# A change to a kernel

A Trainium2 kernel in Tile. Each change is traced through the code before it is run; then its result is given, and at the end why.

## The inputs

From the reference program:

~~~python
D_MODEL = 2048
BATCH = 1
SEQ = 256
DEPTH = 1
CHUNK = 64
Q_BLOCK = 128
EPS = 1e-6
MLA_HEADS = 8
MLA_Q_RANK = 512
MLA_KV_RANK = 512
MLA_NOPE = 128
MLA_ROPE = 64
MLA_V = 128
ROPE_THETA = 10000.0
MLA_WIDTH = MLA_HEADS * MLA_V
GLA_HEADS = 4
GLA_DK = 128
GLA_DV = 256
GLA_GATE_RANK = 16
GLA_GATE_NORMALIZER = 16.0
GLA_KEY = GLA_HEADS * GLA_DK
GLA_VAL = GLA_HEADS * GLA_DV
D_FF = 5632
N_MOD = 9
IN_SPLITS = (MLA_Q_RANK, MLA_KV_RANK, MLA_ROPE,
             GLA_KEY, GLA_KEY, GLA_VAL,
             GLA_GATE_RANK, GLA_VAL,
             D_MODEL, D_MODEL)
D_IN = sum(IN_SPLITS)
kernel_name = 'hybrid_mla_gla_macaron_adaln'
~~~

The reference program's inputs, by name, type and shape:

~~~text
x: float32 [1, 256, 2048]
c: float32 [1, 2048]
positions: int32 [1, 256]
w_ada: float32 [1, 2048, 18432]
b_ada: float32 [1, 18432]
g_ffn1: float32 [1, 2048]
w1_a: float32 [1, 2048, 5632]
w3_a: float32 [1, 2048, 5632]
w2_a: float32 [1, 5632, 2048]
g_mix: float32 [1, 2048]
w_in: float32 [1, 2048, 8272]
g_q_lat: float32 [1, 512]
w_uq: float32 [1, 512, 1536]
g_qn: float32 [1, 128]
g_qr: float32 [1, 64]
g_kv_lat: float32 [1, 512]
w_ukv: float32 [1, 512, 2048]
g_kn: float32 [1, 128]
g_kr: float32 [1, 64]
w_gk_up: float32 [1, 16, 512]
b_gk: float32 [1, 512]
g_gla: float32 [1, 256]
w_proj_a: float32 [1, 1024, 2048]
w_proj_b: float32 [1, 1024, 2048]
w_out: float32 [1, 2048, 2048]
g_ffn2: float32 [1, 2048]
w1_b: float32 [1, 2048, 5632]
w3_b: float32 [1, 2048, 5632]
w2_b: float32 [1, 5632, 2048]
g_final: float32 [1, 2048]
~~~

## The kernel

This version passes the check below. Parts that the changes do not touch are left out, as marked.

~~~python
import math
from contextlib import ExitStack, nullcontext
import numpy as np
import concourse.bass as bass
import concourse.tile as tile
from concourse import mybir
from concourse._compat import with_exitstack
F32 = mybir.dt.float32
F32R = mybir.dt.float32r
I32 = mybir.dt.int32
AF = mybir.ActivationFunctionType
ALU = mybir.AluOpType
AX = mybir.AxisListType
PSUM = bass.MemoryType.PSUM
P = 128
D = 2048
S = 256
TB = 2
KT = D // P
DFF = 5632
NC_FF = DFF // 512
H = 8
EPS = 1e-6
NEG = -3.0e38
MAGIC = 1.5 * 2.0 ** 23
# ... lines 26 to 28 left out
R_GQR, R_GKR, R_GGLA, R_FREQ = 0, 64, 128, 384
NPRO = 6
GROUPS = (1, 5, 10)
STARTS = [sum(GROUPS[:g]) for g in range(len(GROUPS))]
EVERY = [(c, wi) for c in range(NPRO) for wi in range(2)]
FRONT = [[], EVERY[-4:], EVERY[:4]]
def opening_order():
    slots = []
    for gi, (k0, nk) in enumerate(zip(STARTS, GROUPS)):
        by_row = nk - 2 if gi == len(GROUPS) - 1 else nk
        last = FRONT[gi + 1] if gi + 1 < len(GROUPS) else []
        slots += [(gi, *e, k0 + k) for k in range(by_row) for e in FRONT[gi]]
        slots += [(gi, *e, k0 + k) for e in FRONT[gi] for k in range(by_row, nk)]
        slots += [(gi, *e, k0 + k) for e in EVERY if e not in FRONT[gi] + last for k in range(nk)]
        slots += [(gi, *e, k0 + k) for e in last for k in range(nk)]
    return [slots[q:q + 4] for q in range(0, len(slots), 4)]
@with_exitstack
def layer_kernel(ctx: ExitStack, tc: tile.TileContext, a: dict):
    nc = tc.nc
    PE, ACT, DVE, POOL, SP = nc.tensor, nc.scalar, nc.vector, nc.gpsimd, nc.sync
    const = ctx.enter_context(tc.tile_pool(name="const", bufs=1))
    wk = ctx.enter_context(tc.tile_pool(name="wk", bufs=2, reuse_waits="tile"))
    raws = ctx.enter_context(tc.tile_pool(name="raws", bufs=3, reuse_waits="tile"))
    hl = ctx.enter_context(tc.tile_pool(name="hl", bufs=6, reuse_waits="tile"))
    hTp = ctx.enter_context(tc.tile_pool(name="hTp", bufs=1, reuse_waits="tile"))
    psA = ctx.enter_context(tc.tile_pool(name="psA", bufs=2, space=PSUM, reuse_waits="tile"))
    psB = ctx.enter_context(tc.tile_pool(name="psB", bufs=4, space=PSUM, reuse_waits="tile"))
    def bank(name):
        return psB.tile([P, 512], F32, tag="bank", name=name)
    def acc_tile(name):
        return psA.tile([P, TB, 512], F32, tag="acc", name=name)
    def wkA(name):
        return wk.tile([P, 1024], F32, tag="wA", name=name)
    def wkB(name):
        return wk.tile([P, 1024], F32, tag="wB", name=name)
    x_sb = const.tile([P, TB, D], F32, name="x_sb")
    small = const.tile([P, 604], F32, name="small")
    cT, ident, cols, tri, strict, ind = (small[:, 0:16], small[:, 16:144], small[:, 144:346], small[:, 346:474],
                                         small[:, 474:602], small[:, 602:604])
    mhalf = const.tile([P, 16], F32, name="mhalf")
    POOL.memset(mhalf, -0.5)
    mod = const.tile([P, 144], F32, name="mod")
    rows = const.tile([P, 160], F32, name="rows")
    posi = const.tile([P, TB], I32, name="posi")
    ab = [const.tile([P, 2 * KT], F32, name=f"ab{i}") for i in range(3)]
    def rstd_of(dst, ss, n, width):
        t = wk.tile([P, 16], F32, tag="st", name="var", bufs=4)
        DVE.tensor_scalar(t[:, :width], ss, scalar1=1.0 / n, scalar2=EPS, op0=ALU.mult, op1=ALU.add)
        POOL.tensor_tensor(dst, t[:, :width], mhalf[:, :width], op=ALU.pow)
    def load_unit(ap, width=2048, pool=None):
        raw = pool() if pool else raws.tile([P, 2048], F32, tag="raw", name="raw")
        SP.dma_start(raw[:, :width], ap)
        return raw
    last_cast = [None]
    def split_raw(raw, src_cols, n):
# ... lines 84 to 86 left out
        while k * n < src_cols:
            w = min(per * n, src_cols - k * n)
            wh = hl.tile([P, 1024], F32R, tag="wh", name="wh")
            wl = hl.tile([P, 1024], F32R, tag="wl", name="wl")
            src = raw[:, k * n:k * n + w]
            last_cast[0] = ACT.copy(wh[:, :w], src)
            DVE.tensor_tensor(wl[:, :w], src, wh[:, :w].bitcast(F32), op=ALU.subtract)
# ... lines 94 to 97 left out
    def unit_parts(ap, nkt, n):
        return split_raw(load_unit(ap, nkt * n), nkt * n, n)
    def mm3(out, xh, xl, wh, wl, start, stop):
        PE.matmul(out, xh, wh, start=start, stop=False)
        PE.matmul(out, xh, wl, start=False, stop=False)
        PE.matmul(out, xl, wh, start=False, stop=stop)
    rate = [0.0, 0.0]
    def gemm(acc, units, n=512, tbm=None, mid=None, hook=None):
        total = sum(u[1] for u in units)
        tbm = tbm or (0, 0)
        i = 0
        held = []
        def run(tb, parts, i, xs, k0):
            for j, (wh, wl) in enumerate(parts):
                xh, xl = xs(k0 + j, tb)
                out = acc[tb][:, :n] if isinstance(acc, list) else acc[:, tb, :n]
                mm3(out, xh, xl, wh, wl, start=(i + j == 0), stop=(i + j == total - 1))
        for ui, (ap, nkt, k0, xs) in enumerate(units):
            if hook and ui in hook:
                hook[ui]()
            parts = unit_parts(ap, nkt, n)
            if tbm[0] <= ui < tbm[1]:
                held.append((parts, i, xs, k0))
                run(0, *held[-1])
                if ui == tbm[1] - 1:
                    if mid:
                        mid()
                    for h in held:
                        run(1, *h)
            else:
                for j, part in enumerate(parts):
                    if hook and j > 0 and ui + j / nkt in hook:
                        hook[ui + j / nkt]()
                    for tb in range(TB):
                        run(tb, [part], i + j, xs, k0 + j)
            i += nkt
            rate[1] += rate[0]
            while rate[1] >= 1.0:
                fill(1)
                rate[1] -= 1.0
        if hook and len(units) in hook:
            hook[len(units)]()
    ada_q = []
    ada_done = set()
    def ada_unit(c_bc, j, kt, pool=None):
        ada_done.add((j, kt))
        raw = load_unit(a["w_ada"][j, kt], pool=pool)
        dst = mod[:, j * 16 + kt:j * 16 + kt + 1]
        DVE.scalar_tensor_tensor(out=raw, in0=raw, scalar=1.0, in1=c_bc, op0=ALU.mult,
                                 op1=ALU.mult, accum_out=dst)
    def fill(k):
        while k > 0 and ada_q:
            ada_q.pop(0)()
            k -= 1
    def need(j, kt):
        while (j, kt) not in ada_done:
            fill(1)
    def q_ada(c_bc, j):
        for kt in range(KT):
            ada_q.append(lambda kt=kt: ada_unit(c_bc, j, kt))
    warm = []
    pacc = []
    def keep_warm(n):
        for _ in range(n):
            tc.keep_in_program_order(PE.matmul(warm[0], warm[1], warm[1], start=True, stop=True))
    def load_c(pool, first=False):
        c_bc = pool.tile([P, D], F32, tag="cbc", name="c_bc")
        if not first:
            ACT.dma_start(c_bc, a["c"].to_broadcast([P, D]))
            ACT.activation(c_bc, c_bc, AF.Silu)
            return c_bc
        SP.dma_start(small[:, 0:144], a["small"][:, 0:144])
        ones = hl.tile([P, 1024], F32, tag="wh", name="ones")[:, :P]
        POOL.memset(ones, 1.0)
        warm.extend([pacc[0][:, 0, 0:P], ones])
        ACT.activation(mod[:, 0:16], mhalf, AF.Silu)
        sT = wk.tile([P, 16], F32, tag="st", name="silu_c", bufs=4)
        ACT.activation(sT, cT, AF.Silu)
        keep_warm(6)
        for kg in range(4):
            ps = bank("c_ps")
            for k in range(4):
                tc.keep_in_program_order(
                    PE.transpose(ps[:, k * P:(k + 1) * P], sT[:, kg * 4 + k:kg * 4 + k + 1].broadcast_to([P, P]), ident))
            ACT.copy(c_bc[:, kg * 512:(kg + 1) * 512], ps)
        keep_warm(12)
        return c_bc
    def mod_cols(i, lo, hi, c_g):
        sh, sc = 3 * i * 16, (3 * i + 1) * 16
        need(3 * i, hi - 1)
        need(3 * i + 1, hi - 1)
        t = wk.tile([P, 16], F32, tag="st", name="modt", bufs=4)
        w = hi - lo
        DVE.tensor_tensor(ab[i][:, KT + lo:KT + hi], mod[:, sh + lo:sh + hi],
                          cols[:, C_BADA + sh + lo:C_BADA + sh + hi], op=ALU.add)
        DVE.tensor_tensor(t[:, :w], mod[:, sc + lo:sc + hi],
                          cols[:, C_BADA + sc + lo:C_BADA + sc + hi], op=ALU.add)
        DVE.scalar_tensor_tensor(out=ab[i][:, lo:hi], in0=t[:, :w], scalar=1.0,
                                 in1=cols[:, c_g + lo:c_g + hi], op0=ALU.add, op1=ALU.mult)
    def gate_rows(pool, i, scale, name):
        j = 3 * i + 2
        g = pool.tile([P, D], F32, tag="ring", name=name)
        have = set()
        def cols_of(kg):
            if kg not in have:
                have.add(kg)
                need(j, kg * 4 + 3)
                col = wk.tile([P, 16], F32, tag="st", name="gcol", bufs=4)
                k0 = j * 16 + kg * 4
                DVE.tensor_tensor(col[:, 0:4], mod[:, k0:k0 + 4],
                                  cols[:, C_BADA + k0:C_BADA + k0 + 4], op=ALU.add)
                if scale != 1.0:
                    DVE.tensor_scalar(col[:, 0:4], col[:, 0:4], scalar1=scale, scalar2=None, op0=ALU.mult)
                ps = bank("gate_ps")
                PE.transpose(ps[:4, :P], col[:, 0:4], ident)
                row = wk.tile([4, P], F32, tag="grow", name="gate_row", bufs=1)
                ACT.copy(row, ps[:4, :P])
                dst = a["scratch"][i, kg * 512:(kg + 1) * 512]
                POOL.dma_start(dst.rearrange("(k n) -> k n", k=4), row)
                POOL.dma_start(g[:, kg * 512:(kg + 1) * 512],
                               dst.rearrange("(o n) -> o n", o=1).to_broadcast([P, 512]))
            return g[:, kg * 512:(kg + 1) * 512]
        return cols_of
    ss_t = const.tile([P, TB, 4], F32, name="ss_t")
    rs_t = const.tile([P, TB], F32, name="rs_t")
    def sumsq_chunk(tb, n, eng=ACT, early=False):
        j = hl.tile([P, 1024], F32, tag="wl", name="junk") if early else wkA("junk")
        xv, acc = x_sb[:, tb, n * 512:(n + 1) * 512], ss_t[:, tb, n:n + 1]
        if eng is ACT:
            ACT.activation(j[:, :512], xv, AF.Square, accum_out=acc)
        else:
            DVE.scalar_tensor_tensor(out=j[:, :512], in0=xv, scalar=1.0, in1=xv, op0=ALU.mult,
                                     op1=ALU.mult, accum_out=acc)
    def finish_rstd(tb):
        t = wk.tile([P, 16], F32, tag="st", name="ssum", bufs=4)
        DVE.tensor_reduce(t[:, 0:1], ss_t[:, tb, 0:3], axis=AX.X, op=ALU.add)
        DVE.tensor_scalar(t[:, 1:2], t[:, 0:1], scalar1=1.0 / D, scalar2=EPS, op0=ALU.mult, op1=ALU.add)
        DVE.tensor_scalar(t[:, 2:3], ss_t[:, tb, 3:4], scalar1=1.0 / D, scalar2=t[:, 1:2],
                          op0=ALU.mult, op1=ALU.add)
        POOL.tensor_tensor(rs_t[:, tb:tb + 1], t[:, 2:3], mhalf[:, 0:1], op=ALU.pow)
    def new_hT_tb(tb):
        return (hTp.tile([P, KT, P], F32R, tag=f"hTh{tb}", name="hTh"),
                hTp.tile([P, KT, P], F32R, tag=f"hTl{tb}", name="hTl"))
    def next_hT(i):
        hT = []
        def then(tb):
            hT.append(new_hT_tb(tb))
            for kg in range(4):
                with tc.high_priority() if kg == 0 else nullcontext():
                    norm_T(hT, i, tb, kg * 4, 4)
        return hT, then
    def new_hT():
        return [new_hT_tb(tb) for tb in range(TB)]
    def xs_of(hT):
        return lambda k, tb: (hT[tb][0][:, k, :], hT[tb][1][:, k, :])
    def norm_T(hT, i, tb, k0, nk):
        mod_T(hT, i, tb, k0, nk, xn_T(tb, k0, nk))
    last_xn = [None]
    def xn_T(tb, k0, nk, in_order=False):
        w = nk * P
        xn = wkA("xn")
        last_xn[0] = ACT.mul(xn[:, :w], x_sb[:, tb, k0 * P:k0 * P + w], rs_t[:, tb:tb + 1])
        ps = bank("xT")
        for k in range(nk):
            t = PE.transpose(ps[:, k * P:(k + 1) * P], xn[:, k * P:(k + 1) * P], ident)
            if in_order:
                tc.keep_in_program_order(t)
        return ps
    def mod_T(hT, i, tb, k0, nk, ps, early=False):
        w = nk * P
        hf = wkB("hf")
        for k in range(nk):
            kt = k0 + k
            o, s_ = hf[:, k * P:(k + 1) * P], ps[:, k * P:(k + 1) * P]
            if k % 2 == 0 and not early:
                DVE.tensor_scalar(o, s_, scalar1=ab[i][:, kt:kt + 1],
                                  scalar2=ab[i][:, KT + kt:KT + kt + 1], op0=ALU.mult, op1=ALU.add)
            else:
                ACT.activation(o, s_, AF.Identity, scale=ab[i][:, kt:kt + 1],
                               bias=ab[i][:, KT + kt:KT + kt + 1])
        hi = hT[tb][0][:, k0:k0 + nk, :]
        lo = hT[tb][1][:, k0:k0 + nk, :]
        hv = hf[:, :w].rearrange("p (k t) -> p k t", k=nk)
        ACT.copy(hi, hv)
        DVE.tensor_tensor(lo, hv, hi.bitcast(F32), op=ALU.subtract)
    def ffn_act(acc1, acc3):
        s = wkA("silu")
        sv = s.rearrange("p (t n) -> p t n", t=TB)
        ACT.activation(sv, acc1, AF.Silu)
        g = wkB("gact")
        DVE.tensor_tensor(g.rearrange("p (t n) -> p t n", t=TB), acc3, sv, op=ALU.mult)
        return g
    def ffn_gT(g, ring, name):
        gT = ring.tile([P, 2, 4, S], F32R, tag="ring", name=name)
# ... lines 292 to 302 left out
    def resid(acc, g, n, tbs, tail=False, then=None):
        with tc.high_priority() if tail and n == 3 else nullcontext():
            resid_ops(acc, g, n, tbs, tail)
        if tail and n == 3:
            for tb in tbs:
                then(tb)
    def resid_ops(acc, g, n, tbs, tail):
        nt = len(tbs)
        t = wkA("res")
        tv = t[:, :nt * 512].rearrange("p (t n) -> p t n", t=nt)
        av = acc[tbs[0]].unsqueeze(1) if nt == 1 else acc
        DVE.tensor_tensor(tv, av, g(n).unsqueeze(1).broadcast_to([P, nt, 512]), op=ALU.mult)
        xv = x_sb[:, tbs[0]:tbs[0] + nt, n * 512:(n + 1) * 512]
        DVE.tensor_tensor(xv, xv, tv, op=ALU.add)
        for tb in tbs if tail else ():
            sumsq_chunk(tb, n)
            if n == 3:
                finish_rstd(tb)
    def add_product(units, g, n, tail, then, tbm, hook=None):
        g(n)
        if tail and n == 3:
            y = [bank("y0"), bank("y1")]
            gemm(y, units, tbm=tbm, mid=lambda: resid(y, g, n, [0], True, then))
            resid(y, g, n, [1], True, then)
        else:
            y = acc_tile("y")
            gemm(y, units, hook=hook)
            resid(y, g, n, [0, 1], tail)
    def ffn_down(w2, chunks, gTs, flush, g, tail, after=None, then=None):
        def xs_g(i):
            return lambda k, tb: (gTs[i][:, 0, k, tb * P:(tb + 1) * P],
                                  gTs[i][:, 1, k, tb * P:(tb + 1) * P])
        for n in range(4):
            add_product([(w2[c, n], 4, 0, xs_g(i)) for i, c in enumerate(chunks)], g, n, tail, then,
                        (len(chunks) - 3, len(chunks)), hook={2: flush} if n == 0 else None)
            if after:
                after(n)
    def up_units(w, c, xs):
        return [(w[kg, c], 4, kg * 4, xs) for kg in range(4)]
    def ffn_up(w1, w3, chunks, ring, xs, first=False):
        gTs, late = [], []
        def flush():
            while late:
                gTs.append(ffn_gT(late.pop(0), ring, "gT"))
        for c in chunks:
            a1 = acc_tile("a1")
            gemm(a1, up_units(w1, c, xs), tbm=(0, 3) if first and c == chunks[0] else None)
            flush()
            a3 = acc_tile("a3")
            gemm(a3, up_units(w3, c, xs))
            late.append(ffn_act(a1, a3))
        return gTs, flush
    ADA_END = 5
    RATE = 0.75
    with tc.tile_pool(name="f1", bufs=1, reuse_waits="tile") as f1, \
            tc.tile_pool(name="f1r", bufs=7, reuse_waits="tile") as f1r:
        raws_of = opening_order()
        last_group = len(GROUPS) - 1
        late, gTs, todo, g_of, silu_of, sums = [], [], [], {}, {}, {}
        n_raw = [0]
        def ramp_raw():
            n_raw[0] += 1
            n = n_raw[0]
            ring = (n % 5 in (2, 4) if n < 10 else n % 4 == 0) and not late and not gTs
            return (f1r.tile([P, 2048], F32, tag="ring", name="raw") if ring else
                    raws.tile([P, 2048], F32, tag="raw", name="raw"))
        pacc.extend([acc_tile("pacc"), acc_tile("pacc")])
        c_bc = load_c(f1, True)
        for kt in range(KT):
            for j in (1, 0):
                ada_q.append(lambda kt=kt, j=j: ada_unit(c_bc, j, kt, ramp_raw))
        n_ada = len(ada_q)
        for j in (2, 3, 4, 5):
            q_ada(c_bc, j)
        n_all = len(ada_q)
        fill(1)
        for tb in range(TB):
            SP.dma_start(x_sb[:, tb, :], a["x"][tb])
        fill(1)
        SP.dma_start(small[:, 144:604], a["small"][:, 144:604])
        hT = new_hT()
        xs = xs_of(hT)
        early = (2, 3, 5, 6, 7, 9, 10, 12)
        marks = [(len(early) - 1, early[-1]), (25, n_ada), (len(raws_of), n_ada + ADA_END)]
        def target(r):
            if r < len(early):
                return early[r]
            for (r0, n0), (r1, n1) in zip(marks, marks[1:]):
                if r <= r1:
                    return n0 + (n1 - n0) * (r - r0) // (r1 - r0)
        xnT, hfs, lows = {}, {}, []
        h_rows = [(k, 1) for k in range(6)] + [(k, 2) for k in range(6, KT, 2)]
        def x_block(tb, k0):
            ps = xn_T(tb, k0, 4, True)
            for k in range(4):
                xnT[k0 + k, tb] = ps[:, k * P:(k + 1) * P]
            return ps
        def keep_x(tb, k0, ps):
            ACT.copy(x_sb[:, tb, k0 * P:(k0 + 4) * P], ps)
            for k in range(4):
                xnT.pop((k0 + k, tb))
        def h_tiles(known):
            while h_rows:
                k0, n = h_rows[0]
                if any((j, k) not in (known if n > 1 else ada_done) for j in range(2) for k in range(k0, k0 + n)):
                    return
                h_rows.pop(0)
                mod_cols(0, k0, k0 + n, C_GF1)
                hf = wkB("hf") if k0 else hl.tile([P, 1024], F32, tag="wh", name="hf")
                hf = hf[:, :TB * n * P].rearrange("p (t k n) -> p t k n", t=TB, k=n)
                for k in range(n):
                    scale, bias = ab[0][:, k0 + k:k0 + k + 1], ab[0][:, KT + k0 + k:KT + k0 + k + 1]
                    if (k0 + k, 0) in xnT:
                        for tb in range(TB):
                            with tc.issue_after(last_xn[0].ins):
                                ACT.activation(hf[:, tb, k], xnT[k0 + k, tb], AF.Identity, scale=scale, bias=bias)
                    else:
                        with tc.issue_after(last_cast[0].ins) if n > 1 else nullcontext():
                            ACT.activation(hf[:, :, k], x_sb[:, :, (k0 + k) * P:(k0 + k + 1) * P], AF.Identity,
                                           scale=scale, bias=bias)
                hfs[k0] = hf
                if k0 >= GROUPS[0]:
                    high_tiles(k0, n, hf)
        def high_tiles(k0, n, hf):
            for tb in range(TB):
                ACT.copy(hT[tb][0][:, k0:k0 + n, :], hf[:, tb])
            lows.append((k0, n, hf))
        def low_tiles():
            while lows:
                k0, n, hf = lows.pop(0)
                for tb in range(TB):
                    DVE.tensor_tensor(hT[tb][1][:, k0:k0 + n, :], hf[:, tb],
                                      hT[tb][0][:, k0:k0 + n, :].bitcast(F32), op=ALU.subtract)
        def pieces(acc):
            if isinstance(acc, list):
                return [(acc[tb].unsqueeze(1), slice(tb, tb + 1)) for tb in range(TB)]
            return [(acc, slice(0, TB))]
        def add_up(r, gi, e):
            c, wi = e
            acc = pacc[slot_of[e]]
            if c not in sums:
                sums[c] = [f1r.tile([P, 2, TB, 512], F32, tag="ring", name=f"sum{c}"), set()]
            dst, have = sums[c]
            if wi in have:
                for p, ts in pieces(acc):
                    DVE.tensor_tensor(dst[:, wi, ts], p, dst[:, wi, ts], op=ALU.add)
                return
            have.add(wi)
            def copies():
                for p, ts in pieces(acc):
                    ACT.copy(dst[:, wi, ts], p)
            if gi:
                todo.append((r + 1, copies))
            else:
                copies()
        def silu(c):
            silu_of[c] = wkA("silu")
            ACT.activation(silu_of[c], sums[c][0][:, 0].rearrange("p t n -> p (t n)"), AF.Silu)
        def glu(c):
            g_of[c] = wkB("gact")
            DVE.tensor_tensor(g_of[c], sums[c][0][:, 1].rearrange("p t n -> p (t n)"), silu_of.pop(c), op=ALU.mult)
        def finished(r, gi, e):
            if gi < last_group and e in FRONT[gi + 1] and e in FRONT_OPEN:
                return
            add_up(r, gi, e)
            free_slots.append(slot_of.pop(e))
            if gi == last_group:
                c, wi = e
                todo.append((r + 1, lambda: glu(c) if wi else silu(c)))
                if wi:
                    late.append(c)
                    if c < NPRO - 1:
                        todo.append((r + 3, lambda: gTs.append(ffn_gT(g_of.pop(c), f1r, "gT"))))
        def do_todo(upto):
            with tc.issue_after(last_cast[0].ins):
                for t in [t for t in todo if t[0] <= upto]:
                    todo.remove(t)
                    t[1]()
        def product(r, gi, e, k, weights):
            first = e not in slot_of
            if first:
                slot_of[e] = free_slots.pop(0)
            acc = pacc[slot_of[e]]
            last = k == STARTS[gi] + GROUPS[gi] - 1
            stop = last and not (gi < last_group and e in FRONT[gi + 1] and e in FRONT_OPEN)
            for tb in range(TB):
                out = acc[tb] if isinstance(acc, list) else acc[:, tb, :]
                if gi == 0:
                    PE.matmul(out, hfs[k][:, tb, 0], weights, start=first, stop=stop)
                else:
                    mm3(out, *xs(k, tb), *weights, start=first, stop=stop)
            if last:
                finished(r, gi, e)
        FRONT_OPEN = FRONT[1][1:] + FRONT[2]
        for tb in range(TB):
            for n in range(4):
                sumsq_chunk(tb, n, DVE if n % 2 else ACT, True)
            finish_rstd(tb)
            x_ps = x_block(tb, 0)
            keep_warm(9)
            if tb == 0:
                held = x_ps
        x_blocks = [lambda: keep_x(0, 0, held), lambda: keep_x(1, 0, x_ps)]
        x_blocks += [lambda tb=tb, k0=k0: keep_x(tb, k0, x_block(tb, k0)) for k0 in (4, 8, 12) for tb in range(TB)]
        pacc.append([bank("pacc0"), bank("pacc1")])
        slot_of, free_slots = {}, [0, 1, 2]
        x_again = [lambda tb=tb: SP.dma_start(x_sb[:, tb, :], a["x"][tb]) for tb in range(TB)]
        for r, grp in enumerate(raws_of):
            known = set(ada_done)
            fill(int(target(r)) - (n_all - len(ada_q)))
            if r == 0:
                h_tiles(known)
            raw = ramp_raw()
            SP.dma_start(raw, a["w_open"][r])
            if grp[0][0] == 0:
                weights = [raw[:, q * 512:(q + 1) * 512] for q in range(4)]
            else:
                if grp[0][0] == 1 and len(pacc) < 4:
                    pacc.append([bank("pacc2"), bank("pacc3")])
                    free_slots.insert(0, 3)
                weights = split_raw(raw, 2048, 512)
                do_todo(r)
            if r == 3:
                high_tiles(0, 1, hfs[0])
            low_tiles()
            h_tiles(known)
            assert not h_rows or all(k < h_rows[0][0] for _, _, _, k in grp), (r, grp, h_rows)
            if any(k0 <= k < k0 + n for k0, n, _ in lows for _, _, _, k in grp):
                low_tiles()
            for q, ((gi, c, wi, k), w) in enumerate(zip(grp, weights)):
                product(r, gi, (c, wi), k, w)
                if gi == 0 and x_blocks and q < 3:
                    x_blocks.pop(0)()
            if not h_rows and x_again:
                x_again.pop(0)()
            if grp[-1][0] == last_group and (c, wi) not in FRONT[-1] and 3 in free_slots:
                free_slots.remove(3)
        do_todo(len(raws_of) + 3)
        with tc.issue_after(last_cast[0].ins):
            ACT.dma_start(posi, a["pos"])
            ACT.dma_start(rows[:, 0:128], a["rows"][:, 0:128].to_broadcast([P, 128]))
            ACT.dma_start(rows[:, 128:160], a["freq"].to_broadcast([P, 32]))
        rate[0] = RATE
        g_row = gate_rows(f1r, 0, 0.5, "ga1")
        ffn_down(a["w2_a"], list(range(NPRO)), gTs, lambda: gTs.append(ffn_gT(g_of.pop(NPRO - 1), f1r, "gT")), g_row, False)
        chunks = range(NPRO, NC_FF)
        gTs, flush = ffn_up(a["w1_a"], a["w3_a"], chunks, f1r, xs)
        mod_cols(1, 0, 16, C_GMX)
        hT, then = next_hT(1)
        ffn_down(a["w2_a"], list(chunks), gTs, flush, g_row, True, after=lambda n: fill(1000 if n == 2 else 0),
                 then=then)
        rate[0] = 0.0
    xs = xs_of(hT)
    def parts_T(dst_hi, dst_lo, src):
        ACT.copy(dst_hi, src)
        DVE.tensor_tensor(dst_lo, src, dst_hi.bitcast(F32), op=ALU.subtract)
    def v3(t, n=512):
        return t.rearrange("p (t n) -> p t n", t=TB)[:, :, :n]
    win = a["w_in"]
    def in_units(i):
        return [(win[kg, i], 4, kg * 4, xs) for kg in range(4)]
    I_KV, I_GA, I_GO, I_H, I_GB = 0, 1, 5, 7, 11
    with tc.tile_pool(name="mx", bufs=1, reuse_waits="tile") as mx:
        m_sb = mx.tile([P, TB, D], F32, name="m_sb")
        oT = lambda name: (mx.tile([P, 8, S], F32R, tag="oTh", name=name + "h"),
                           mx.tile([P, 8, S], F32R, tag="oTl", name=name + "l"))
        with tc.tile_pool(name="mla", bufs=1, reuse_waits="tile") as ml:
            posf = ml.tile([P, TB], F32, name="posf")
            DVE.tensor_copy(posf, posi)
            scr = wkA("scr")
            part = lambda i: scr[:, i * 64:(i + 1) * 64]
            ang = part(0)
            for tb in range(TB):
                DVE.tensor_scalar(ang[:, tb * 32:(tb + 1) * 32], rows[:, 128:160],
                                  scalar1=posf[:, tb:tb + 1], scalar2=None, op0=ALU.mult)
            a1r = ml.tile([P, 64], F32R, name="a1r")
# ... lines 579 to 581 left out
            turn, tx, tr = part(2), part(3), part(4)
            def frac(dst, src):
                DVE.tensor_scalar(tr, src, scalar1=MAGIC, scalar2=None, op0=ALU.add)
                DVE.tensor_scalar(tr, tr, scalar1=-MAGIC, scalar2=None, op0=ALU.add)
                DVE.tensor_tensor(dst, src, tr, op=ALU.subtract)
            terms = [(a1r.bitcast(F32), j) for j in (4, 3)] + [(a2, j) for j in (3, 2)]
            terms += [(a2, 1), (a1r.bitcast(F32), 2), (a2, 0), (a1r.bitcast(F32), 1),
                      (a1r.bitcast(F32), 0)]
            for i, (src, j) in enumerate(terms):
# ... lines 591 to 595 left out
                else:
                    DVE.tensor_tensor(turn, turn, tx, op=ALU.add)
            frac(turn, turn)
            tbv = lambda t: t.rearrange("p (t f) -> p t f", t=TB)
            sn, cs, nsn = tbv(part(5)), tbv(part(6)), tbv(part(7))
            def sin_of(dst):
                DVE.tensor_scalar(tx, turn, scalar1=2.0 * math.pi, scalar2=3.1415925,
                                  op0=ALU.mult, op1=ALU.min)
                DVE.tensor_scalar(tx, tx, scalar1=-3.1415925, scalar2=None, op0=ALU.max)
                ACT.activation(dst.rearrange("p t f -> p (t f)"), tx, AF.Sin)
            sin_of(sn)
            DVE.tensor_scalar(turn, turn, scalar1=0.25, scalar2=None, op0=ALU.add)
            frac(turn, turn)
            sin_of(cs)
            DVE.tensor_scalar(nsn, sn, scalar1=-1.0, scalar2=None, op0=ALU.mult)
            scale = 192.0 ** -0.5
            gq = part(8)
            DVE.tensor_scalar(gq, rows[:, 0:64], scalar1=scale, scalar2=None, op0=ALU.mult)
            tabs = []
            for g in (gq, rows[:, 64:128]):
                ta = ml.tile([P, TB, 64], F32, name=f"ta{len(tabs)}")
                tb_ = ml.tile([P, TB, 64], F32, name=f"tb{len(tabs)}")
# ... lines 618 to 624 left out
            gqk = ml.tile([P, 1], F32, name="gqk")
            DVE.scalar_tensor_tensor(out=gqk, in0=cols[:, C_GQN:C_GQN + 1], scalar=scale,
                                     in1=cols[:, C_GKN:C_GKN + 1], op0=ALU.mult, op1=ALU.mult)
            def latent(parts, c_g, name):
                junk = wkA("junk")
                ss = wk.tile([P, 16], F32, tag="st", name="lss", bufs=4)
                rs = ml.tile([P, TB], F32, tag="lrs", name="lrs", bufs=2)
                jv = junk.rearrange("p (t n) -> p t n", t=TB)
                shape = lambda t, v: t.rearrange("p (e d) -> p e d", e=2) if len(v.shape) == 3 else t
                for tb in range(TB):
                    ACT.activation(shape(jv[:, tb], parts[tb]), parts[tb], AF.Square,
                                   accum_out=ss[:, tb:tb + 1])
                rstd_of(rs, ss[:, :TB], 512, TB)
                ln = wkB("ln")
# ... lines 639 to 642 left out
                hi = ml.tile([P, 4, S], F32R, name=name + "h")
                lo = ml.tile([P, 4, S], F32R, name=name + "l")
                def finish():
                    for kk in range(2):
# ... lines 647 to 659 left out
                        parts_T(hi[:, kk * 2:kk * 2 + 2, :], lo[:, kk * 2:kk * 2 + 2, :], lv)
                return finish, lambda k, tb: (hi[:, k, tb * P:(tb + 1) * P], lo[:, k, tb * P:(tb + 1) * P])
            acc = acc_tile("lat")
            gemm(acc, in_units(I_KV), tbm=(0, 3))
# ... lines 664 to 675 left out
            q_done, cq = latent([accs[tb][:, :, 0:256] for tb in range(TB)], C_GQL, "cq")
            def rope(dst, src, tab, nh):
                ta, tbb = tab
                t1 = wkA("rp1")[:, :TB * nh * 64].rearrange("p (t h d) -> p t h d", t=TB, h=nh)
                t2 = wkB("rp2")[:, :TB * nh * 64].rearrange("p (t h d) -> p t h d", t=TB, h=nh)
                bc = lambda t, s: t[:, :, s].unsqueeze(2).broadcast_to([P, TB, nh, s.stop - s.start])
                DVE.tensor_tensor(t1, src, bc(ta, slice(0, 64)), op=ALU.mult)
                DVE.tensor_tensor(t2[:, :, :, 0:32], src[:, :, :, 32:64], bc(tbb, slice(0, 32)), op=ALU.mult)
                DVE.tensor_tensor(t2[:, :, :, 32:64], src[:, :, :, 0:32], bc(tbb, slice(32, 64)), op=ALU.mult)
                DVE.tensor_tensor(dst, t1, t2, op=ALU.add)
            glr = mx.tile([P, TB, 16], F32, name="glr")
            junk = wkA("junk")
            kss = wk.tile([P, 16], F32, tag="st", name="kss", bufs=4)
            krs = ml.tile([P, TB], F32, name="krs")
# ... lines 690 to 692 left out
            for tb in range(TB):
                ACT.copy(glr[:, tb], accs[tb][:, 1, 256:272])
                ACT.activation(junk[:, :64], accs[tb][:, 0, 256:320], AF.Square, accum_out=kss[:, tb:tb + 1])
            rstd_of(krs, kss[:, :TB], 64, TB)
            for tb in range(TB):
# ... lines 698 to 700 left out
            kpeT = ml.tile([P, S], F32, name="kpeT")
            qpT = ml.tile([P, 2, S], F32, name="qpT")
            POOL.memset(kpeT[64:P], 0.0)
            POOL.memset(qpT[64:P], 0.0)
            def kpe_done():
                ps = bank("kpe_ps")
                for tb in range(TB):
                    PE.transpose(ps[:64, tb * P:(tb + 1) * P], kpe[:, tb, 0, :], ident)
                ACT.copy(kpeT[0:64], ps[:64, :S])
            def gate_a(n, hook):
                acc = acc_tile("ga")
                gemm(acc, in_units(I_GA + n), hook=hook)
                ACT.activation(m_sb[:, :, n * 512:(n + 1) * 512], acc, AF.Sigmoid)
            oa = oT("oa")
            def mla_pair(hp, k_hook):
                v4 = lambda t, d: t.rearrange("p (t h d) -> p t h d", t=TB, h=2)
                ka = [bank("ka0"), bank("ka1")]
                gemm(ka, [(a["w_ukv"][hp], 4, 0, ckv)], hook=k_hook)
# ... lines 719 to 723 left out
                kss = wk.tile([P, 16], F32, tag="st", name="kss", bufs=4)
                DVE.tensor_reduce(kss[:, 0:4], sk[:, :512].rearrange("p (g d) -> p g d", g=4),
                                  axis=AX.X, op=ALU.add)
                krs = ml.tile([P, 4], F32, tag="krs2", name="krs2", bufs=2)
                rstd_of(krs, kss[:, 0:4], 128, 4)
                knx = wkB("kn")
                kn = v4(knx[:, 0:512], 128)
                vv = ml.tile([P, TB, 2, 128], F32, tag="vv", name="vv")
# ... lines 732 to 737 left out
                def queries(hook):
# ... lines 739 to 743 left out
                    qss = wk.tile([P, 16], F32, tag="st", name="qss", bufs=4)
                    for tb in range(TB):
                        DVE.tensor_reduce(qss[:, tb * 2:tb * 2 + 2],
                                          sqv[:, tb, 0:256].rearrange("p (h d) -> p h d", h=2),
                                          axis=AX.X, op=ALU.add)
                        DVE.tensor_reduce(qss[:, 4 + tb * 2:6 + tb * 2],
                                          sqv[:, tb, 256:384].rearrange("p (h d) -> p h d", h=2),
                                          axis=AX.X, op=ALU.add)
                    qrs = ml.tile([P, 8], F32, tag="qrs", name="qrs", bufs=2)
                    rstd_of(qrs[:, 0:4], qss[:, 0:4], 128, 4)
                    rstd_of(qrs[:, 4:8], qss[:, 4:8], 64, 4)
                    qx = ml.tile([P, 1024], F32, tag="qx", name="qx")
# ... lines 756 to 764 left out
                def tr(name, src, w):
                    ps = bank(name)
                    for h in range(2):
                        for tb in range(TB):
                            PE.transpose(ps[:w, h * S + tb * P:h * S + (tb + 1) * P],
                                         src[:, tb, h, :], ident)
                    return ps
                flat = lambda t: t.rearrange("p h t -> p (h t)")
                def keys_T():
                    st["k"] = ml.tile([P, 2, S], F32, tag="kT", name="kT")
                    ACT.copy(flat(st["k"]), tr("kT_ps", kn, P))
                def queries_T():
                    st["q"] = ml.tile([P, 2, S], F32, tag="qT", name="qT")
                    ACT.mul(flat(st["q"]), tr("qT_ps", st["qn"], P), gqk)
                    ACT.copy(flat(qpT[0:64]), tr("qpT_ps", st["qp0"], 64)[:64, :])
                def scores():
                    st["p"] = []
                    for qb in range(2):
                        L = P * (qb + 1)
                        ps = bank("sc_ps")
                        sv = ps[:, :2 * L].rearrange("p (h k) -> p h k", h=2)
                        for h in range(2):
                            qs = slice(qb * P, (qb + 1) * P)
                            PE.matmul(sv[:, h], st["q"][:, h, qs], st["k"][:, h, :L],
                                      start=True, stop=False)
                            PE.matmul(sv[:, h], qpT[:, h, qs], kpeT[:, :L], start=False, stop=True)
                        DVE.memset(sv[0:64, :, L - 64:L], NEG)
                        mxs = wk.tile([P, 16], F32, tag="st", name="mxs", bufs=4)
                        DVE.tensor_reduce(mxs[:, 0:2], sv, axis=AX.X, op=ALU.max)
                        DVE.tensor_scalar(mxs[:, 0:2], mxs[:, 0:2], scalar1=-1.0, scalar2=None, op0=ALU.mult)
                        pr = ml.tile([P, 2, L], F32, tag=f"pr{qb}", name="pr")
# ... lines 796 to 802 left out
                def probs_T():
                    p0, p1 = st["p"]
                    st["pT"] = []
                    for h in range(2):
                        ps = bank("pT_ps")
                        PE.transpose(ps[:, 0:128], p0[:, h, 0:128], ident)
                        PE.transpose(ps[:, 128:256], p1[:, h, 0:128], ident)
                        PE.transpose(ps[:, 256:384], p1[:, h, 128:256], ident)
                        pT = wkA("pT")
                        ACT.copy(pT[:, :384], ps[:, :384])
                        st["pT"].append(pT)
                def outputs():
                    for h in range(2):
                        pT = st["pT"][h]
                        po = bank("o_ps")
                        PE.matmul(po[:, 0:S], vv[:, 0, h, :], pT[:, 0:S], start=True, stop=False)
                        PE.matmul(po[:, P:S], vv[:, 1, h, :], pT[:, S:384], start=False, stop=True)
                        parts_T(oa[0][:, hp * 2 + h, :], oa[1][:, hp * 2 + h, :], po[:, :S])
# ... lines 821 to 829 left out
        def o_xs(o):
            return lambda k, tb: (o[0][:, k, tb * P:(tb + 1) * P], o[1][:, k, tb * P:(tb + 1) * P])
# ... lines 832 to 837 left out
        with tc.tile_pool(name="late", bufs=1, reuse_waits="tile") as lt, ExitStack() as ctx2:
# ... lines 839 to 843 left out
            with tc.tile_pool(name="gla", bufs=1, reuse_waits="tile") as gl:
                ggla = gl.tile([P, 256], F32, name="ggla")
                ACT.dma_start(ggla, a["rows"][:, 128:384].to_broadcast([P, 256]))
                wgk = gl.tile([17, 512], F32, name="wgk")
                ACT.dma_start(wgk, a["w_gk"])
                glrT = gl.tile([17, S], F32, name="glrT")
# ... lines 850 to 854 left out
                la = gl.tile([P, TB, 512], F32, name="la")
# ... lines 856 to 864 left out
                dec = gl.tile([P, 16], F32, name="dec")
# ... lines 866 to 871 left out
                G = {}
                def out_gate(i, hook):
                    go = acc_tile("go")
                    gemm(go, in_units(I_GO + i), hook=hook)
                    G[i] = gl.tile([P, TB, 2, 256], F32, tag="G", name="G")
                    ACT.activation(G[i].rearrange("p t h d -> p t (h d)"), go, AF.Silu)
                    Gv = G[i].rearrange("p t h d -> p (t h) d")
                    DVE.tensor_tensor(Gv, Gv, ggla.unsqueeze(1).broadcast_to([P, 4, 256]), op=ALU.mult)
                def gla_head(h, hook):
# ... lines 881 to 894 left out
                    qd = gl.tile([P, TB, P], F32, tag="qd", name="qd")
                    kd = gl.tile([P, TB, P], F32, tag="kd", name="kd")
                    ke = gl.tile([P, TB, P], F32, tag="ke", name="ke")
                    vg = gl.tile([P, TB, 256], F32, tag="vg", name="vg")
# ... lines 899 to 903 left out
                    at = gl.tile([P, TB, P], F32, tag="at", name="at")
                    POOL.memset(at, 0.0)
                    qkT = gl.tile([P, 512], F32, tag="qkT", name="qkT")
                    st = gl.tile([P, 3, 256], F32, tag="st3", name="st3")
# ... lines 908 to 924 left out
                    def scores():
                        ps = bank("at_ps")
                        for tb in range(TB):
                            PE.matmul(ps[:, tb * P:(tb + 1) * P], qkT[:, S + tb * P:S + (tb + 1) * P],
                                      qkT[:, tb * P:(tb + 1) * P], start=True, stop=True)
                        for tb in range(TB):
                            DVE.copy_predicated(at[:, tb], tri.bitcast(I32), ps[:, tb * P:(tb + 1) * P])
                    out = {}
                    def outputs():
# ... lines 934 to 943 left out
                        gss = wk.tile([P, 16], F32, tag="st", name="gss", bufs=4)
                        grs = gl.tile([P, TB], F32, tag="grs", name="grs", bufs=2)
# ... lines 946 to 957 left out
                    def outputs_T():
                        on = out["on"]
                        ps = bank("ob_ps")
                        for k in range(2):
                            for tb in range(TB):
                                PE.transpose(ps[:, k * S + tb * P:k * S + (tb + 1) * P],
                                             on[:, tb * 256 + k * P:tb * 256 + (k + 1) * P], ident)
                        parts_T(ob[0][:, h * 2:h * 2 + 2, :], ob[1][:, h * 2:h * 2 + 2, :],
                                ps.rearrange("p (k t) -> p k t", k=2))
# ... lines 967 to 971 left out
                def gate_b(n, hook=None):
                    acc = acc_tile("gb")
                    gemm(acc, in_units(I_GB + n), hook=hook)
                    sb = wkB("sb")
                    ACT.activation(v3(sb), acc, AF.Sigmoid)
                    return sb
                def proj_b(n, sb):
                    acc = acc_tile("pb")
                    gemm(acc, [(a["w_proj_b"][kg, n], 4, kg * 4, o_xs(ob)) for kg in range(2)])
                    DVE.tensor_tensor(v3(sb), acc, v3(sb), op=ALU.mult)
                    mv = m_sb[:, :, n * 512:(n + 1) * 512]
                    DVE.tensor_tensor(mv, mv, v3(sb), op=ALU.add)
# ... lines 984 to 990 left out
            def merge_T(kg):
                for tb in range(TB):
                    ps = bank("mT_ps")
                    for k in range(4):
                        PE.transpose(ps[:, k * P:(k + 1) * P],
                                     m_sb[:, tb, (kg * 4 + k) * P:(kg * 4 + k + 1) * P], ident)
                    parts_T(mT[tb][0][:, kg * 4:kg * 4 + 4, :], mT[tb][1][:, kg * 4:kg * 4 + 4, :],
                            ps.rearrange("p (k t) -> p k t", k=4))
# ... lines 999 to 1003 left out
            lt2 = ctx2.enter_context(tc.tile_pool(name="late2", bufs=1, reuse_waits="tile"))
# ... lines 1005 to 1013 left out
    with tc.tile_pool(name="f2", bufs=1, reuse_waits="tile") as f2, \
            tc.tile_pool(name="f2r", bufs=7, reuse_waits="tile") as f2r:
        xs = xs_of(hT)
        c_bc = load_c(f2)
        q_ada(c_bc, 8)
        rate[0], rate[1] = 0.5, -4.0
        gTs, flush = ffn_up(a["w1_b"], a["w3_b"], range(6), f2r, xs, True)
# ... lines 1021 to 1024 left out
        gTs, flush = ffn_up(a["w1_b"], a["w3_b"], chunks, f2r, xs)
        gfin = f2.tile([P, D], F32, tag="cbc", name="gfin")
        ACT.dma_start(gfin, a["g_final"].to_broadcast([P, D]))
        def scale_g(n):
            if n < 3:
                for tb in range(TB):
                    xv = x_sb[:, tb, n * 512:(n + 1) * 512]
                    DVE.tensor_tensor(xv, xv, gfin[:, n * 512:(n + 1) * 512], op=ALU.mult)
        def finish(tb):
            r = rs_t[:, tb:tb + 1]
            part = lambda n: x_sb[:, tb, n * 512:(n + 1) * 512]
            DVE.scalar_tensor_tensor(out=part(3), in0=part(3), scalar=r, in1=gfin[:, 1536:2048],
                                     op0=ALU.mult, op1=ALU.mult)
            SP.dma_start(a["out"][tb, :, 1536:2048], part(3))
            ACT.mul(part(0), part(0), r)
            ACT.dma_start(a["out"][tb, :, 0:512], part(0))
            DVE.tensor_scalar(part(2), part(2), scalar1=r, scalar2=None, op0=ALU.mult)
            SP.dma_start(a["out"][tb, :, 1024:1536], part(2))
            ACT.mul(part(1), part(1), r)
            ACT.dma_start(a["out"][tb, :, 512:1024], part(1))
        ffn_down(a["w2_b"], list(chunks), gTs, flush, g_row, True, after=scale_g, then=finish)
def _units(w):
    K, N = w.shape
    return np.ascontiguousarray(
        w.reshape(K // 512, 4, 128, N // 512, 512).transpose(0, 3, 2, 1, 4)
    ).reshape(K // 512, N // 512, 128, 2048)
def _cols(v):
    return v.reshape(-1, 128).T
# ... lines 1053 to 1077 left out
    same = (t[:, None] // 64) == (t[None, :] // 64)
# ... lines 1079 to 1088 left out
def kernel(**inputs):
# ... lines 1090 to 1093 left out
    aps = {k: nc.dram_tensor(f"in_{k}", v.shape, mybir.dt.from_np(v.dtype), kind="ExternalInput").ap()
           for k, v in arrays.items()}
    aps["out"] = nc.dram_tensor("out", (TB, P, D), F32, kind="ExternalOutput").ap()
    aps["scratch"] = nc.dram_tensor("scratch", (3, D), F32).ap()
# ... lines 1098 to 1102 left out
~~~

## The check

Each version is built for the chip and then run in the instruction-level simulator with its race detector on. The run must end, and the outputs must be finite and agree with the reference within bounds. A version can fail by a data race, a semaphore race, a deadlock, NaN or inf, wrong values, a read of memory that it has not written, or a refusal by the build. The simulator fills memory that was never written with NaN and refuses most reads of bytes that still belong to an earlier tile. Tile gives a tile its slot at its first write; tiles of one tag take their slots in the order in which the code first writes them, while other ready work may be reordered; a deadlock over slots is found when the kernel is built. The race detector takes semaphore waits and drains, with what follows from them, as order. Queue order serves between TensorE's matmuls and transposes, except in the row-tile case below; on another engine it does not order a compute instruction's write after an earlier compute instruction's read, whatever the distance. It also counts as data races, when nothing orders them, two engines on one PSUM bank and 32-partition quadrant, reads included; two matmuls from different row tiles of one tiling mode into one bank and quadrant; and two Pool instructions in which different Q7 cores both read or both write the same 16 partitions, the cores being counted from each operand's start partition. A wait on an engine's compute instruction covers its earlier compute instructions. Most reads of SBUF or PSUM bytes last written under another tensor's name are refused, padding included.

## Change 1, to the kernel above

~~~diff
--- before.py
+++ after.py
@@ -48,8 +48,8 @@
     PE, ACT, DVE, POOL, SP = nc.tensor, nc.scalar, nc.vector, nc.gpsimd, nc.sync
     const = ctx.enter_context(tc.tile_pool(name="const", bufs=1))
     wk = ctx.enter_context(tc.tile_pool(name="wk", bufs=2, reuse_waits="tile"))
-    raws = ctx.enter_context(tc.tile_pool(name="raws", bufs=3, reuse_waits="tile"))
-    hl = ctx.enter_context(tc.tile_pool(name="hl", bufs=6, reuse_waits="tile"))
+    raws = ctx.enter_context(tc.tile_pool(name="raws", bufs=4, reuse_waits="tile"))
+    hl = ctx.enter_context(tc.tile_pool(name="hl", bufs=5, reuse_waits="tile"))
     hTp = ctx.enter_context(tc.tile_pool(name="hTp", bufs=1, reuse_waits="tile"))
     psA = ctx.enter_context(tc.tile_pool(name="psA", bufs=2, space=PSUM, reuse_waits="tile"))
     psB = ctx.enter_context(tc.tile_pool(name="psB", bufs=4, space=PSUM, reuse_waits="tile"))
@@ -138,13 +138,14 @@
         if hook and len(units) in hook:
             hook[len(units)]()
     ada_q = []
+    last_ada = [None]
     ada_done = set()
     def ada_unit(c_bc, j, kt, pool=None):
         ada_done.add((j, kt))
         raw = load_unit(a["w_ada"][j, kt], pool=pool)
         dst = mod[:, j * 16 + kt:j * 16 + kt + 1]
-        DVE.scalar_tensor_tensor(out=raw, in0=raw, scalar=1.0, in1=c_bc, op0=ALU.mult,
-                                 op1=ALU.mult, accum_out=dst)
+        last_ada[0] = DVE.scalar_tensor_tensor(out=raw, in0=raw, scalar=1.0, in1=c_bc, op0=ALU.mult,
+                                               op1=ALU.mult, accum_out=dst)
     def fill(k):
         while k > 0 and ada_q:
             ada_q.pop(0)()
@@ -228,6 +229,11 @@
         else:
             DVE.scalar_tensor_tensor(out=j[:, :512], in0=xv, scalar=1.0, in1=xv, op0=ALU.mult,
                                      op1=ALU.mult, accum_out=acc)
+    def early_rstd():
+        t = wk.tile([P, 16], F32, tag="st", name="ssum", bufs=4)
+        DVE.tensor_reduce(t[:, 0:TB], ss_t, axis=AX.X, op=ALU.add)
+        DVE.tensor_scalar(t[:, TB:2 * TB], t[:, 0:TB], scalar1=1.0 / D, scalar2=EPS, op0=ALU.mult, op1=ALU.add)
+        return POOL.tensor_tensor(rs_t, t[:, TB:2 * TB], mhalf[:, 0:TB], op=ALU.pow)
     def finish_rstd(tb):
         t = wk.tile([P, 16], F32, tag="st", name="ssum", bufs=4)
         DVE.tensor_reduce(t[:, 0:1], ss_t[:, tb, 0:3], axis=AX.X, op=ALU.add)
@@ -360,10 +366,10 @@
         last_group = len(GROUPS) - 1
         late, gTs, todo, g_of, silu_of, sums = [], [], [], {}, {}, {}
         n_raw = [0]
-        def ramp_raw():
+        def ramp_raw(ring=None):
             n_raw[0] += 1
-            n = n_raw[0]
-            ring = (n % 5 in (2, 4) if n < 10 else n % 4 == 0) and not late and not gTs
+            if ring is None:
+                ring = n_raw[0] % 5 == 0 and n_raw[0] > 15 and not late and not gTs
             return (f1r.tile([P, 2048], F32, tag="ring", name="raw") if ring else
                     raws.tile([P, 2048], F32, tag="raw", name="raw"))
         pacc.extend([acc_tile("pacc"), acc_tile("pacc")])
@@ -375,11 +381,8 @@
         for j in (2, 3, 4, 5):
             q_ada(c_bc, j)
         n_all = len(ada_q)
-        fill(1)
         for tb in range(TB):
             SP.dma_start(x_sb[:, tb, :], a["x"][tb])
-        fill(1)
-        SP.dma_start(small[:, 144:604], a["small"][:, 144:604])
         hT = new_hT()
         xs = xs_of(hT)
         early = (2, 3, 5, 6, 7, 9, 10, 12)
@@ -391,6 +394,7 @@
                 if r <= r1:
                     return n0 + (n1 - n0) * (r - r0) // (r1 - r0)
         xnT, hfs, lows = {}, {}, []
+        first_hf = [None]
         h_rows = [(k, 1) for k in range(6)] + [(k, 2) for k in range(6, KT, 2)]
         def x_block(tb, k0):
             ps = xn_T(tb, k0, 4, True)
@@ -415,7 +419,7 @@
                     if (k0 + k, 0) in xnT:
                         for tb in range(TB):
                             with tc.issue_after(last_xn[0].ins):
-                                ACT.activation(hf[:, tb, k], xnT[k0 + k, tb], AF.Identity, scale=scale, bias=bias)
+                                first_hf[0] = ACT.activation(hf[:, tb, k], xnT[k0 + k, tb], AF.Identity, scale=scale, bias=bias)
                     else:
                         with tc.issue_after(last_cast[0].ins) if n > 1 else nullcontext():
                             ACT.activation(hf[:, :, k], x_sb[:, :, (k0 + k) * P:(k0 + k + 1) * P], AF.Identity,
@@ -496,14 +500,20 @@
         FRONT_OPEN = FRONT[1][1:] + FRONT[2]
         for tb in range(TB):
             for n in range(4):
-                sumsq_chunk(tb, n, DVE if n % 2 else ACT, True)
-            finish_rstd(tb)
-            x_ps = x_block(tb, 0)
-            keep_warm(9)
-            if tb == 0:
-                held = x_ps
-        x_blocks = [lambda: keep_x(0, 0, held), lambda: keep_x(1, 0, x_ps)]
-        x_blocks += [lambda tb=tb, k0=k0: keep_x(tb, k0, x_block(tb, k0)) for k0 in (4, 8, 12) for tb in range(TB)]
+                sumsq_chunk(tb, n, ACT if n == 3 or tb + n == 3 else DVE, True)
+        pow_ = early_rstd()
+        fill(1)
+        tc.add_manual_dep(last_ada[0].ins, pow_.ins.name,
+                          mybir.DependencyInfo(mybir.DependencyClass.Sync, mybir.DependencyReason.SCHED_ONLY),
+                          reason="GpSimd first: it waits while VectorE reads two operands from SBUF")
+        fill(1)
+        SP.dma_start(small[:, 144:604], a["small"][:, 144:604])
+        first = [(k0, tb, x_block(tb, k0)) for k0 in (0, 4) for tb in range(TB)]
+        for k0, tb, ps in first[2:]:
+            keep_x(tb, k0, ps)
+        keep_warm(6)
+        x_blocks = [lambda: keep_x(0, 0, first[0][2]), lambda: keep_x(1, 0, first[1][2])]
+        x_blocks += [lambda tb=tb, k0=k0: keep_x(tb, k0, x_block(tb, k0)) for k0 in (8, 12) for tb in range(TB)]
         pacc.append([bank("pacc0"), bank("pacc1")])
         slot_of, free_slots = {}, [0, 1, 2]
         x_again = [lambda tb=tb: SP.dma_start(x_sb[:, tb, :], a["x"][tb]) for tb in range(TB)]
@@ -512,7 +522,7 @@
             fill(int(target(r)) - (n_all - len(ada_q)))
             if r == 0:
                 h_tiles(known)
-            raw = ramp_raw()
+            raw = ramp_raw(True if grp[0][0] == 0 else None)
             SP.dma_start(raw, a["w_open"][r])
             if grp[0][0] == 0:
                 weights = [raw[:, q * 512:(q + 1) * 512] for q in range(4)]
@@ -532,7 +542,8 @@
             for q, ((gi, c, wi, k), w) in enumerate(zip(grp, weights)):
                 product(r, gi, (c, wi), k, w)
                 if gi == 0 and x_blocks and q < 3:
-                    x_blocks.pop(0)()
+                    with tc.issue_after(first_hf[0].ins):
+                        x_blocks.pop(0)()
             if not h_rows and x_again:
                 x_again.pop(0)()
             if grp[-1][0] == last_group and (c, wi) not in FRONT[-1] and 3 in free_slots:
~~~

### Trace

**Step 1. The hunks in order.**
- Pools: `raws` 3→4 slots, `hl` 6→5 slots. `hl` carries two tags, `wh` and `wl`.
- `ada_unit` stores its VectorE instruction in `last_ada`.
- New `early_rstd` reads `ss_t`, writes an `st` tile, then all of `rs_t`.
- `ramp_raw(ring=None)`: new rule for choosing the `ring` tag or the `raw` tag.
- Both `fill(1)` calls and the load of `small[:, 144:604]` move later.
- `first_hf` records the ACT instruction that writes the first `hf`.
- Opening: a new split of the sums of squares, one power, a manual dependency, four blocks transposed up front, `keep_warm(6)`, and a shorter `x_blocks`.
- Group 0 weights are forced into `ring`; the popped `x_blocks` run inside `issue_after(first_hf[0].ins)`.

**Step 2. Space.** A `raws` slot is 2048·4 = 8192 bytes, so it grows by 8192. `hl` loses one slot in each of two tags, 2·4096 = 8192. The net is zero, so the total equals that of the version that fits.

**Step 3. Five `wh` slots in the opening.** `ones` holds one until the last `keep_warm(6)`. `hf` for k0 = 0 holds another until `high_tiles(0, 1, hfs[0])` and `low_tiles()` at r = 3. At r = 3 `split_raw` writes two `wh` tiles of 1024 columns for 2048 columns. That makes four of five. At r = 4 the fifth slot and that of `ones` serve. The eight `junk` tiles pass through five `wl` slots, each released after its single write. The opening fits.

**Step 4. Five slots where `gemm` holds three units.** Does `tbm=(0, 3)` now deadlock? A unit has 2048 columns and a `wh` tile 1024, so it has at least two tiles; part of `split_raw` is left out, but the tile's width bounds this. Three held units use six tiles in each tag. With two units held, four slots are taken; unit 2's first tile takes the fifth, and its second tile needs a release. The last readers of unit 0's tiles are in `run(1, *h)`, written in the code after unit 2's split.

Order in the code is not order in the schedule here. What does `run(1, *held[0])` need? Its weights were split long before, `xs` is ready, and its output is `acc[:, 1]` or `acc[1]`, another bank than `run(0, ...)` writes. No `keep_in_program_order` wraps `mm3`. These matmuls read nothing of unit 2 and take no slot: in `acc_tile` both halves are one tile, and in the tail the units before `tbm[0]` = 2 (five chunks, `(2, 5)`) have already written `y[1]`.

So they are ready work while unit 2's second copy waits for a slot. Tile may schedule them first, and they release unit 0's tiles. `mid` runs `resid` on `y[0]` only, and `run(1)` does not read its result. There is no cycle: the first tile of unit 0 depends on nothing of unit 2. The cost is a changed PE order, not a hang. Lines 664 to 675 and `split_raw` are partly left out; nothing is assumed of them.

**Step 5. `early_rstd`.** `sumsq_chunk(tb, n, ...)` writes all eight columns of `ss_t`: ACT for (0,3), (1,2), (1,3), VectorE for the other five. `DVE.tensor_reduce(t[:, 0:TB], ss_t, axis=AX.X, ...)` goes from [128,2,4] to [128,2]. `t[:, TB:2 * TB]` is columns 2 and 3, written before the power reads them. The power is on Pool with SBUF operands at partition 0, and `mhalf` was memset. The formula is mean plus `EPS` to the −0.5, as in `finish_rstd`. The values agree apart from rounding. The Trainium skill warns that a VectorE read after a VectorE write needs a semaphore; `t` is a tile, so Tile places that wait.

**Step 6. The manual dependency.** The call names `last_ada[0].ins` first and `pow_.ins.name` second. `issue_after` adds its edge from the later instruction to the earlier one; read that way, the first product with `c_bc` waits for the power. The power needs the two VectorE instructions before it and, through them, the sums; none reads `raw` or `mod`. The opposite direction gives no cycle either, since `ada_unit` reads only `raw` and `c_bc`. `last_ada[0]` is set by the `fill(1)` just above, so it is not `None`.

**Step 7. Moved loads.** `cols` lives in `small[:, 144:346]`. Its first reader is `mod_cols(0, 0, 1, C_GF1)` at r = 0, after the moved DMA in the code. `ident` is in columns 16 to 143, loaded by `load_c`. By r = 0 two `ada` units are done, equal to `target(0)` = 2, as before. The assert on `h_rows` sees the same counts.

**Step 8. PSUM.** Four `c_ps` banks are each released by `ACT.copy`. The list `first` takes four banks: (0,0), (0,1), (4,0), (4,1). `keep_x` empties the last two at once. `pacc0` and `pacc1` get slots at first write, in r = 0, q = 2, because slots 0 and 1 of `free_slots` serve q = 0 and 1. Before that, `keep_x(0, 0, ...)` and `keep_x(1, 0, ...)` release the other two. The blocks for k0 = 8 and 12 use the remaining two banks in turn. At most four are live.

**Step 9. Which `x` is read.** `keep_x(tb, 4, ps)` overwrites columns 512 to 1023 of `x_sb` after `xn_T(tb, 4, 4)` and the sums read them; Tile orders the write after these reads. Blocks 8 and 12 read columns from 1024 on, untouched. At r = 0 `(0, 0)` is still in `xnT`, so `first_hf` is set for both `tb`. Row 1 becomes ready at r = 2, when `xnT` no longer has it, and `h_tiles` reads `x_sb`, as it should. Six entries in `x_blocks` are popped by the end of r = 1.

**Step 10. `issue_after(first_hf[0].ins)`.** The ACT work inside is `keep_x` and `xn_T`. `first_hf` is itself behind `last_xn`, the block (1, 4), and needs `ab[0]`. Nothing it needs comes from the popped blocks. The edges all point backwards.

**Step 11. The `ring` tag.** Seven slots of 8192 bytes. First writes run raw0, sum0, sum1, raw1, sum2, sum3, raw2, sum4. The eighth needs raw0 free, whose products at r = 0 are independent of sum4. Then six sums leave one slot for a raw, and each such raw is released by its own cast or `ada` product. After `late` fills, no raw takes `ring`. Slots come from a free pool, so a long-lived sum does not block.

**Step 12. Weighing.** No certain fault was found. The riskiest point is the sixth `wh` tile among three held units with five slots. It is closed by `for h in held: run(1, *h)`, whose matmuls for unit 0 are ready without unit 2. If the scheduler did not move them forward, a deadlock at the build would be met first. The forecast is that the version passes.

Verdict before the run: it passes the check (chance of passing: 73 in 100).

### Result

The version deadlocked.

~~~text
DeadlockException: Deadlock detected!
Tile raw_5883 (needed by I-5884, InstDMACopy from kernel.py::80) is waiting for a slot of tag 'raw' (without tag= or offset=, a tile's tag is its name) of pool 'raws' (bufs=4); all of that tag's slots are held by raw_5688, raw_5746, raw_5795, raw_5829.
Tile wh_5694 (needed by I-5696, InstTensorCopy from kernel.py::92) is waiting for a slot of tag 'wh' (without tag= or offset=, a tile's tag is its name) of pool 'hl' (bufs=5); all of that tag's slots are held by wh_5646, wh_5650, wh_5668, wh_5672, wh_5690.
If the tiles on a line above must be live at the same time, raise bufs= for their tag or give some of them another tag.
  line 1109, in kernel: with tile.TileContext(nc) as tc:
~~~

## Trying a fix

`wh_5694`, first written by I-5696, waits while five `wh` slots are held. Counting numbers, `wh_5646`/`wh_5650`, `wh_5668`/`wh_5672` and `wh_5690`/`wh_5694` are three units' pairs. From I-5696 to `raw_5746` there is room for one subtraction, 12 matmuls of `run(0, ...)`, 36 of `run(1, *h)` and no `mid`: likely the `lat` gemm with `tbm=(0, 3)`. It holds six tiles; `bufs=5` set this off. Step 4 relied on tb 1 matmuls passing unit 2 in the schedule. The build shows they did not, likely because both halves share one `acc` tile. `raw_5688` then keeps its slot and `raw_5883` waits behind. The code's order must suffice with five slots. Capping held units at two inside `gemm` covers all callers, the tail and `ffn_up` included, and keeps the traded space.

~~~diff
--- before.py
+++ after.py
@@ -106,4 +106,6 @@
         total = sum(u[1] for u in units)
         tbm = tbm or (0, 0)
+        if tbm[1] - tbm[0] > 2:
+            tbm = (tbm[1] - 2, tbm[1]) if mid else (tbm[0], tbm[0] + 2)
         i = 0
         held = []
~~~

Two held units take four of five slots in each tag, and their `run(1, *h)` is written before the next split, so code order alone frees them. With `mid` the window keeps its end, so `y[0]` is complete there; each half keeps its accumulation order. Pool sizes stay unchanged. The remaining risk is a left-out user of `wh` or `wl`, or a later race or deadlock hidden so far. A pass is likelier than not. Chance of passing: 77 in 100.

The patched version passed the check.

The pass confirms that holding two units at a time clears the deadlock with `bufs=5` and `bufs=4` kept; it was not run on a chip. That is a cure: code order alone now suffices. Given up is the third unit in the held window, also in the tail. The first tail, in `f1`, did not need that: the stuck window has no `mid`, so it is not a tail's, and the failing build had already given slots to all `wh` tiles of the `f1` tail, which comes earlier in the code. Naming the `lat` gemm, and the shared `acc` tile as the obstacle, stayed a guess, partly over left-out lines.

## Why change 1 failed

Tiles of one tag are first written in code order, and a slot is free again only after its tile's last reader. Where every slot of the tag is held by a tile whose last reader is written after a later first write of the same tag, only reordering can save the build, and the check allows reordering without promising it. Before the change, six slots in `hl` matched three held units of two tiles exactly, so code order sufficed.

On a chip. The build stops while the instructions are being ordered, so no program exists and nothing reaches a chip.

The trace in hindsight. Step 4 visited the place and counted rightly, then closed it wrongly: "These matmuls read nothing of unit 2 and take no slot: in `acc_tile` both halves are one tile". It took it as settled that operands and banks alone decide readiness. The check says that other ready work may be reordered, but no printed line shows that `run(1, ...)` is ready before unit 2's `run(0, ...)`. The absence of `keep_in_program_order` was taken as freedom to reorder, which is closing on the absence of a rule.

Step 4 also gave the tail and the one-tile case one verdict, although the tail writes `y0` and `y1`. For the tail in `f1` the verdict held: it holds three units as well, and the failing build got past it with five slots. The tail in `f2` comes after the stuck window, and the patched version caps it, so no run tests it with three units and five slots. Step 12 ranked this place first as a risk, yet still forecast a pass. The ring order in step 11 and the bank count in step 8 hold. The patched version shows no second fault outside the held windows that it caps.

To carry over. When a change lowers `bufs` of a pool whose tiles a loop holds for a second pass, count the tiles live before that pass is written. If they exceed the slots, do not rely on the second pass being moved forward: one window may get through that way and another not.
